# A change to a kernel

A Trainium2 kernel in raw Bass. Each change is traced through the code before it is run; then its result is given, and at the end why.

## The inputs

From the reference program:

~~~python
D_MODEL = 1024
BATCH = 1
SEQ = 1024
DEPTH = 2
DEC_BATCH = 8
DEC_SEQ = 1
PAST_LEN = 2048
PAGE_SIZE = 128
N_MIXERS = 2
HEAD_DIM = 64
RWKV_HEADS = D_MODEL // HEAD_DIM
DECAY_LORA = 64
AAA_LORA = 64
GATE_LORA = 128
N_MIX_VEC = 6
ATT_HEADS = D_MODEL // HEAD_DIM
KV_HEADS = 4
GROUP = ATT_HEADS // KV_HEADS
WINDOW = 128
ATT_BLOCK = 128
ROPE_DIM = HEAD_DIM // 4
ROPE_THETA = 500000.0
D_FF = 4 * D_MODEL
N_RWKV = (DEPTH + N_MIXERS - 1) // N_MIXERS
N_ATTN = DEPTH // N_MIXERS
NORM_EPS = 1e-6
LNX_EPS = 64e-5
N_ADA = 6
kernel_name = 'rwkv7_swa_sink_hybrid_decode_step'
~~~

The reference program's inputs, by name, type and shape:

~~~text
x_prompt: float32 [1, 1024, 1024]
x_sample: float32 [8, 1, 1024]
c_prompt: float32 [1, 1024]
c_sample: float32 [8, 1024]
state_wkv: float32 [1, 8, 16, 64, 64]
state_shift: float32 [1, 8, 1024]
cache_k: float32 [1, 8, 128, 4, 64]
cache_v: float32 [1, 8, 128, 4, 64]
norm1_g: float32 [2, 1024]
norm2_g: float32 [2, 1024]
ada_w: float32 [2, 1024, 6144]
ada_b: float32 [2, 6144]
mlp_up: float32 [2, 1024, 4096]
mlp_down: float32 [2, 4096, 1024]
final_g: float32 [1024]
rw_mix: float32 [1, 6, 1024]
rw_wr: float32 [1, 1024, 1024]
rw_wk: float32 [1, 1024, 1024]
rw_wv: float32 [1, 1024, 1024]
rw_wo: float32 [1, 1024, 1024]
rw_w0: float32 [1, 1024]
rw_w1: float32 [1, 1024, 64]
rw_w2: float32 [1, 64, 1024]
rw_a0: float32 [1, 1024]
rw_a1: float32 [1, 1024, 64]
rw_a2: float32 [1, 64, 1024]
rw_g1: float32 [1, 1024, 128]
rw_g2: float32 [1, 128, 1024]
rw_kk: float32 [1, 1024]
rw_ka: float32 [1, 1024]
rw_rk: float32 [1, 16, 64]
rw_lnx_g: float32 [1, 1024]
rw_lnx_b: float32 [1, 1024]
at_wqkv: float32 [1, 1024, 1536]
at_bqkv: float32 [1, 1536]
at_wo: float32 [1, 1024, 1024]
at_sink: float32 [1, 16]
~~~

## The kernel

This version passes the check below. Parts that the changes do not touch are left out, as marked.

~~~python
from contextlib import ExitStack, contextmanager
import numpy as np
import concourse.bass as bass
from concourse import mybir
F32 = mybir.dt.float32
F32R = mybir.dt.float32r
ALU = mybir.AluOpType
ACT = mybir.ActivationFunctionType
AX = mybir.AxisListType.X
D = 1024
DB = D // 128
SEQ = 1024
DEC = 8
NV = 1 + DEC
# ... lines 15 to 78 left out
    def __init__(self, eng, sem, per=0, i=0, base=0):
        self.eng, self.sem, self.n = eng, sem, 0
# ... lines 81 to 88 left out
        self.sems.append(self.nc.alloc_semaphore(name=name))
# ... lines 90 to 101 left out
def build(nc, io):
    with ExitStack() as root:
# ... lines 104 to 111 left out
        net.gain = sb("gain", [128, 4, DB, NV])
# ... lines 113 to 125 left out
        with ExitStack() as high:
# ... lines 127 to 129 left out
            net.raw = high.enter_context(nc.sbuf_tensor("raw", [128, 2, DB, 128], F32))
            with ExitStack() as first:
                net.raw2 = first.enter_context(nc.sbuf_tensor("raw2", [128, 2, DB, 128], F32))
            net.wL = high.enter_context(nc.sbuf_tensor("wL", [128, 2, DB, 128], F32R))
        net.early = lambda q: [net.shared[:, (3 * q + i) * TT:(3 * q + i + 1) * TT] for i in range(3)]
        with ExitStack() as rwkv:
# ... lines 136 to 138 left out
            with ExitStack() as mixed:
# ... lines 140 to 146 left out
                with ExitStack() as lora:
                    with ExitStack() as first:
                        net.kraw = first.enter_context(nc.sbuf_tensor("kvr_raw", [128, 2, DB, 128], F32))
                        net.kwH, net.kwL = (first.enter_context(nc.sbuf_tensor(f"kvr_w{n}", [128, 2, DB, 128], F32R)) for n in "HL")
                    net.lwH, net.lwL = (lora.enter_context(nc.sbuf_tensor(f"lora_w{n}", [128, 2, DB, LORA], F32R)) for n in "HL")
                    with ExitStack() as first:
                        net.s_lateS = nc.alloc_semaphore(name="late_shift")
                        net.X = first.enter_context(nc.sbuf_tensor("X0", [128, DB, TOK], F32))
# ... lines 155 to 173 left out
        with ExitStack() as plain:
            one = [plain.enter_context(nc.sbuf_tensor(f"one{n}", [128, DB, TOK], F32R)) for n in "HL"]
# ... lines 176 to 188 left out
    at = CONST_AT[name]
# ... lines 190 to 195 left out
        sem = lambda name: net.semaphore(f"{tag}_{name}")
        self.ring = ctx.enter_context(nc.sbuf_tensor(f"{tag}_ring", [128, slots, self.GROUP], F32)) if ring is None else ring
        self.strips = [ctx.enter_context(nc.sbuf_tensor(f"{tag}_strip{i}", [128, 512], F32))[:] for i in range(strips)] if strip is None else [strip]
        self.acc = ctx.enter_context(nc.psum_tensor(f"{tag}_acc", [128, 512], F32)) if acc is None else acc
# ... lines 200 to 233 left out
    at = PARAM_AT["ada_b"] + first
# ... lines 235 to 239 left out
    at = PARAM_AT[("norm1_g", "norm2_g")[slot % 2]] + DB * layer
# ... lines 241 to 243 left out
    at = (layer * N_ADA + part) * DB
    return net.mod[:, at:at + DB, :]
def panel_of(w, m):
    return w[:, bass.ds(m, 128)].rearrange("(k p) m -> p k m", p=128)
# ... lines 248 to 250 left out
        first = [(0, 0), (0, 1), (1, 0), (1, 1), (0, 2), (1, 2)] if g == 0 else [(j, t) for j in range(2) for t in range(NT)]
# ... lines 252 to 259 left out
def stage_tail(net, layer):
    nc, io = net.nc, net.io
    up, down = io["mlp_up"][layer], io["mlp_down"][layer]
    wo = io["rw_wo"][0] if layer == 0 else io["at_wo"][0]
    gates = {"o": mod_part(net, layer, 2), "d": mod_part(net, layer, 5)}
    X, HH, HL, GH, GL, raw, wH, wL = net.X, net.HH, net.HL, net.GH, net.GL, net.raw, net.wH, net.wL
# ... lines 266 to 279 left out
    for u, (kind, p, _) in enumerate(order):
# ... lines 281 to 285 left out
    PROMPT = TT - DEC
# ... lines 287 to 292 left out
    with ExitStack() as ctx:
        def sb(name, shape, dt=F32):
            return ctx.enter_context(nc.sbuf_tensor(f"t{layer}_{name}", shape, dt))
        def sem(name):
            return net.semaphore(f"t{layer}_{name}")
# ... lines 298 to 305 left out
        acc = [bank(f"acc{i}") for i in range(4)]
        spare = [bank(f"spare{i}") for i in range(4)]
# ... lines 308 to 310 left out
        s_high, s_low, s_done, s_add, s_smp = sem("high"), sem("low"), sem("done"), sem("add"), sem("smp")
        s_g, s_gh, s_gl = sem("g"), sem("gh"), sem("gl")
        s_relu = sem("relu")
        s_sq, s_first, s_sum, s_one, s_mean, s_root, s_rs = sem("sq"), sem("first"), sem("sum"), sem("one"), sem("mean"), sem("root"), sem("rs")
        s_xn, s_xs, s_xs2, s_aff, s_nh, s_nl = sem("xn"), sem("xs"), sem("xs2"), sem("aff"), sem("nh"), sem("nl")
# ... lines 316 to 545 left out
        def _(act):
# ... lines 547 to 595 left out
            def affine(q):
# ... lines 597 to 599 left out
                gain, shift = (net.param[:, PARAM_AT[x] + b:PARAM_AT[x] + b + 1] for x in ("rw_lnx_g", "rw_lnx_b"))
# ... lines 601 to 707 left out
        def _(dve):
# ... lines 709 to 784 left out
            def squared(i):
                x = gsq[:, i % 3, :]
                dve.wait_ge(s_relu, i + 1)
                dve.tensor_tensor(x, x, x, ALU.mult).then_inc(s_g, 1)
# ... lines 789 to 893 left out
            else:
                for i in range(5, len(TILES)):
# ... lines 896 to 906 stand in the diff
    return [(j, ps, pairs[r - 1] if r else None) for r, (j, ps) in enumerate(pairs)]
def ranges_of(ps):
    return [(t * TT, (t + 1) * TT) for t in range(NT)] if len(ps) == 2 else [(q * TQ, (q + 1) * TQ) for q in (2 * ps[0], 2 * ps[0] + 1)]
def stage_last(net):
    nc, io = net.nc, net.io
    layer = 1
    up, down, wo = io["mlp_up"][layer], io["mlp_down"][layer], io["at_wo"][0]
    gates = {"o": mod_part(net, layer, 2), "d": mod_part(net, layer, 5)}
    gain, shift = net.gain[:, 2 * layer + 1], mod_part(net, layer, 3)
    X, raw, wH, wL, shared = net.X, net.raw, net.wH, net.wL, net.shared
    rounds = mlp_rounds()
    R = len(rounds)
    jobs = [("o", m, q) for q in range(4) for m in range(DB)]
    weights, ends, mids, mid_bank = [], {}, [], {}
    def add_down(r, pair, ps, wide):
        spans = ranges_of(ps)
        for i in range(4):
            weights.append(("d", r, i))
        units = [(m, s) for s in spans for m in range(DB)] if wide else [(m, s) for m in range(DB) for s in spans]
        for n, (m, s) in enumerate(units):
# ... lines 927 to 932 stand in the diff
            for p in ps:
                ends["p", r, name] = len(jobs)
                jobs.append(("p", r, name, p))
        at = len(jobs)
        if mid:
            add_down(r, *mid, False)
# ... lines 939 to 949 stand in the diff
    job_at = {what: u for u, what in enumerate(jobs)}
# ... lines 951 to 955 left out
    for what in jobs:
        added.append((added[-1] if added else 0) + (what[0] in "od"))
    turn, before, piece_at = {}, {}, {}
    for r, (_, ps, _) in enumerate(rounds):
# ... lines 960 to 984 stand in the diff
        s += k
    step_of = {i: (a, z) for i, a, z in step_at.values()}
    with ExitStack() as ctx:
        def sb(name, shape, dt=F32):
            return ctx.enter_context(nc.sbuf_tensor(f"t1_{name}", shape, dt))
        def sem(name):
            return net.semaphore(f"t1_{name}")
        def bank(name):
            return ctx.enter_context(nc.psum_tensor(f"t1_{name}", [128, 512], F32))
        with ExitStack() as under:
            area32 = [under.enter_context(nc.sbuf_tensor(f"t1_plain{i}", [128, n * TQ], F32)) for i, n in enumerate((56, 56, 20))]
        area = [sb(f"area{i}", [128, n * TQ], F32R) for i, n in enumerate((56, 56, 20))]
# ... lines 997 to 1003 stand in the diff
        tmp = [[shared[:, (4 * p + k) * TQ:(4 * p + k + 1) * TQ] for k in range(4)] for p in range(2)]
        sq, rs, sums = tmp[1][0], tmp[1][1:3], [tmp[0][0], tmp[1][3]]
        def pieces(at, of=area):
            return of[at // 56][:, at % 56 * TQ:(at % 56 + 1) * TQ]
        def combined(p, c, i, low, of=area):
# ... lines 1009 to 1012 left out
        def prepared_place(q, k, low):
            n = 8 * low + k
# ... lines 1015 to 1020 stand in the diff
            return combined(p, c, i, 1, area32)
        G = [area[2][:, 8 * low * TQ:(8 + 8 * low) * TQ].rearrange("p (k t) -> p k t", k=2) for low in range(2)]
        spare_units = area32[2][:, 16 * TQ:16 * TQ + 1024]
# ... lines 1024 to 1029 left out
        def wo_place(m):
            if m < 2:
                return [x[:, m] for x in (wH, wL)]
            at = 8 * TQ + (m - 2) * 2048
            return [area[1][:, at + 1024 * low:at + 1024 * low + 1024].rearrange("p (k m) -> p k m", k=DB) for low in range(2)]
# ... lines 1035 to 1041 stand in the diff
        s_sq, s_first, s_sum, s_one, s_mean, s_root, s_rs = sem("sq"), sem("first"), sem("sum"), sem("one"), sem("mean"), sem("root"), sem("rs")
        s_xn, s_xs, s_xs2, s_aff = sem("xn"), sem("xs"), sem("xs2"), sem("aff")
        s_t, s_ch, s_cl = sem("t"), sem("ch"), sem("cl")
        s_p1, s_r11, s_u2, s_u3, s_c22, s_c21, s_c12 = sem("p1"), sem("r11"), sem("u2"), sem("u3"), sem("c22"), sem("c21"), sem("c12")
        s_relu, s_g, s_gh, s_gl = sem("relu"), sem("g"), sem("gh"), sem("gl")
        s_fg, s_ft, s_fsq, s_fm, s_froot, s_finv, s_fy = sem("fg"), sem("ft"), sem("fsq"), sem("fm"), sem("froot"), sem("finv"), sem("fy")
        s_fout = [sem("fout0"), sem("fout1")]
        net.retire()
        block = ctx.enter_context(nc.Block())
# ... lines 1051 to 1058 stand in the diff
            def load_up(r, half, second):
                n = 2 * half + second
                if r:
                    sp.wait_ge(s_low, weight_at["p", r - 1, ("P7", "P3", "P5", "P4")[n]] + 1)
# ... lines 1063 to 1065 left out
            def load_down(r, i):
                pair = rounds[r - 1][0]
                if i == 0:
                    sp.wait_ge(s_low, weight_at["p", r - 1, "P6"] + 1)
                elif i == 1:
                    if r > 1:
                        sp.wait_ge(s_low, weight_at["d", r - 1, 3] + 1)
                else:
# ... lines 1074 to 1086 stand in the diff
            load_x(2)
            load_x(3)
            sp.wait_ge(s_done, 3 * DB)
# ... lines 1090 to 1102 left out
            for i, (at, n) in enumerate(TILES):
                sp.wait_ge(s_fy, 2 * i + 2)
                to = io["out_y_prompt"][0, at:at + n] if n == 128 else io["out_y_sample"].rearrange("b o d -> (b o) d")
# ... lines 1106 to 1109 left out
        def _(pool):
            def low(w):
                pool.wait_ge(s_high, w + 1)
                high, to = slot(w)
                pool.tensor_tensor(to, raw_unit(unit_of(weights[w])), high.bitcast(F32), ALU.subtract).then_inc(s_low, 1)
            def down_low(r, i):
                low(weight_at["d", r, i])
# ... lines 1117 to 1123 stand in the diff
                pool.wait_ge(s_unit[2], 16 * (r + 1))
                pool.tensor_tensor(q11, q11, q21, ALU.subtract).then_inc(s_wsum, 1)
# ... lines 1126 to 1145 left out
        def _(pe):
            def three(out, high, low, h, l, begin, end):
                pe.matmul(out, high, h, start=begin, stop=False, skip_group_check=True)
                pe.matmul(out, high, l, start=False, stop=False, skip_group_check=True)
                return pe.matmul(out, low, h, start=False, stop=end, skip_group_check=True)
            def projection(u):
# ... lines 1152 to 1160 left out
                ins.then_inc(s_done, 1)
            def mean_square(q):
                pe.wait_ge(s_sum, (q + 1) * (DB - 1))
                if q:
                    pe.wait_ge(s_mean, q)
# ... lines 1166 to 1201 stand in the diff
                    ins = three(out[:, 0:TQ], high[:, i, :], low[:, i, :], combined(p, c, i, 0), combined(p, c, i, 1), fresh and i == 0, i == 3)
                ins.then_inc(s_done, 1)
            def hidden(u):
                _, r, m, _, (a, z) = jobs[u]
                w, n = weight_at["d", r, m // 2], mid_bank[u]
                s, ps = r - 1, rounds[r - 1][1]
                pe.wait_ge(s_low, w + 1)
# ... lines 1209 to 1222 stand in the diff
                pe.wait_ge(s_add, added[mids[R][0] + ((at + n - 1) // TT + 1) * DB - 1])
                if i == 0:
                    pe.wait_ge(s_r11, len(turn))
                if i >= 2:
                    pe.wait_ge(s_fy, 2 * i - 2)
                for h in range(2):
                    to = spare[2 * (i % 2) + h][:].rearrange("p (q c) -> p q c", q=4)
                    for q in range(4):
                        ins = pe.transpose(to[0:n, q, :], X[:, 4 * h + q, at:at + n], ident)
# ... lines 1232 to 1250 left out
                finish(i)
        @block.scalar
# ... lines 1253 to 1260 stand in the diff
                    act.wait_ge(s_done, u + 1)
                    if what[0] == "d":
                        act.wait_ge(s_unit[4 + what[2] % 2], 16 * (2 * (what[1] - 1) + what[2] // 2 + 1))
                    elif what[2] in ("P1", "P2", "P4"):
                        act.wait_ge(s_unit[UNIT[what[2]]], 16 * (what[1] + 1))
                    else:
                        act.wait_ge(s_wsum, 4 * what[1] + ("P7", "P5", "P6", "P3").index(what[2]) + 1)
                    act.activation(slot(w)[0], raw_unit(unit_of(what)), ACT.Copy).then_inc(s_high, 1)
# ... lines 1269 to 1272 left out
            def square(u, m, q):
# ... lines 1274 to 1278 left out
                else:
                    if q * (DB - 1) + m > 1:
                        act.wait_ge(s_sum, q * (DB - 1) + m - 1)
                    act.activation(sq, X[:, m, quarter[q]], ACT.Square).then_inc(s_sq, 1)
            def roots(q):
                act.wait_ge(s_mean, q + 1)
                act.activation(rs[q % 2], rs[q % 2], ACT.Sqrt).then_inc(s_root, 1)
            def normed(q, k):
                b, n = ORDER[k], TQ if q < 3 else PROMPT
                x = plain_place(q, b)[:, 0:n]
                act.wait_ge(s_xn, q * DB + k + 1)
# ... lines 1290 to 1301 stand in the diff
                    act.wait_ge(s_done, 4 * DB)
                act.activation(combined(p, c, i, 0), combined(p, c, i, 1, area32), ACT.Copy).then_inc(s_ch, 1)
            def fill(r, x, n=0):
# ... lines 1305 to 1337 stand in the diff
                if i == 0:
                    act.wait_ge(s_gl, PIECES)
                if i >= 2:
                    act.wait_ge(s_fm, 2 * i - 2)
                for h in range(2):
# ... lines 1343 to 1345 left out
                    act.activation(fsq[0:n], spare[2 * s + h][0:n], ACT.Square, accum_out=ss[0:n, s, h:h + 1]).then_inc(s_fsq, 1)
                act.wait_ge(s_fm, 2 * i + 2)
# ... lines 1348 to 1364 stand in the diff
                if q:
# ... lines 1366 to 1399 stand in the diff
                    _, r, m, _, (a, _) = what
                    refill(u)
# ... lines 1402 to 1411 left out
        def _(dve):
            def add_gated(u, out, gate, m, a, z, smps):
                dve.wait_ge(s_done, u + 1)
                e = min(z, SEQ)
                x = X[:, m, a:e]
                ins = dve.scalar_tensor_tensor(out=x, in0=out[:, 0:e - a], scalar=gate[:, m, 0:1], in1=x, op0=ALU.mult, op1=ALU.add)
                if z <= SEQ:
                    ins.then_inc(s_add, 1)
                    return
                dve.wait_ge(s_add, added[u] - 1)
                dve.tensor_tensor(smp[:], out[:, SEQ - a:z - a], gate[:, m, 1:NV], ALU.mult).then_inc(s_smp, 1)
                dve.wait_ge(s_smp, smps)
                dve.tensor_tensor(X[:, m, SEQ:TOK], X[:, m, SEQ:TOK], smp[:], ALU.add).then_inc(s_add, 1)
# ... lines 1425 to 1431 left out
            def mean(q):
                dve.wait_ge(s_one, q + 1)
                dve.tensor_scalar(rs[q % 2], spare[0][:, 0:TQ], 1.0 / D, EPS, ALU.mult, ALU.add).then_inc(s_mean, 1)
# ... lines 1435 to 1437 left out
            def normalise(q, k):
                b = ORDER[k]
                x = plain_place(q, b)
                dve.wait_ge(s_rs, q + 1)
# ... lines 1442 to 1458 stand in the diff
                    ins = dve.tensor_tensor(t3, b22, t3, ALU.subtract)
                elif j == 2:
                    dve.wait_ge(s_t, n - 1)
                    ins = dve.tensor_tensor(t2, b22, t1, ALU.subtract)
                else:
                    dve.wait_ge(s_t, n)
                    ins = dve.tensor_tensor(t4, b21, t2, ALU.subtract)
                ins.then_inc(s_t, 1)
            def combined_low(n):
                p, c, i = n // 28, n % 28 // 4, n % 4
                high, low = combined(p, c, i, 0), combined(p, c, i, 1)
                dve.wait_ge(s_ch, n + 1)
                dve.wait_ge(s_t, 16 * (p + 1))
                dve.tensor_tensor(low, combined(p, c, i, 1, area32), high.bitcast(F32), ALU.subtract).then_inc(s_cl, 1)
            def prepared_low(q, b):
                dve.wait_ge(s_ph, q * DB + b + 1)
                dve.tensor_tensor(prepared_place(q, b, 1), X[:, b, quarter[q]], prepared_place(q, b, 0).bitcast(F32), ALU.subtract).then_inc(s_pl, 1)
            def fill(r, x, n=0):
# ... lines 1477 to 1514 stand in the diff
                dve.wait_ge(s_fsq, 2 * i + 2)
# ... lines 1516 to 1535 left out
            smps = 0
            for u in range(4 * DB):
# ... lines 1538 to 1552 left out
                if q:
                    for k in SPREAD.get(m, ()):
# ... lines 1555 to 1600 stand in the diff
                        if t == 1 and m in (2, 5):
# ... lines 1602 to 1613 left out
        self.eng, self.sem, self.n = eng, sem, 0
# ... lines 1615 to 1622 left out
def stage_front(net):
    nc, io = net.nc, net.io
    X, hx = net.X, net.hx
    with ExitStack() as ctx:
        def sb(name, shape, dt=F32):
            return ctx.enter_context(nc.sbuf_tensor(f"f_{name}", shape, dt))
        def sem(name):
            return net.semaphore(f"f_{name}")
# ... lines 1631 to 1638 left out
        s_const, s_param, s_c, s_xs, s_shift, s_w = sem("const"), sem("param"), sem("c"), sem("xs"), sem("shift"), sem("w")
# ... lines 1640 to 1644 left out
        s_xn, s_pad0, s_gain, s_smp, s_hA, s_hD, s_hi, s_lo, s_pad = sem("xn"), sem("pad0"), sem("gain"), sem("smp"), sem("hA"), sem("hD"), sem("hi"), sem("lo"), sem("pad")
# ... lines 1646 to 1651 left out
        shift = mod_part(net, 0, 0)
        gain = net.gain[:, 0]
# ... lines 1654 to 1698 left out
        def _(pe):
            def turn(what):
# ... lines 1701 to 1917 left out
        self.net, self.which, self.places = net, which, places
        sem = lambda name: net.semaphore(f"{tag}_{name}")
# ... lines 1920 to 1923 left out
        at = DB * self.which[q // DB] + q % DB
# ... lines 1925 to 1934 left out
        at = PARAM_AT["rw_mix"]
# ... lines 1936 to 1950 left out
        def sem(name):
            return net.semaphore(f"lora_{name}")
# ... lines 1953 to 1957 left out
        acc = ctx.enter_context(nc.psum_tensor("lora_accg", [128, NT, 512], F32))
        ps = ctx.enter_context(nc.psum_tensor("lora_ps", [128, NT, 512], F32))
# ... lines 1960 to 2042 left out
            def second(b):
                pe.wait_ge(s_w2, 64)
                pe.wait_ge(s_in, 2 * NT)
                for n in range(NT):
                    q, t = b * NT + n, slice(n * TT, (n + 1) * TT)
                    if q >= 2:
                        pe.wait_ge(s_ow, q - 1)
                    pe.matmul(bank_w(q), w2[0:64, b * 128:(b + 1) * 128], inner[0:64, t], start=True, stop=True).then_inc(s_pw, 1)
                    if q >= 2:
                        pe.wait_ge(s_oa, q - 1)
                    pe.matmul(bank_a(q), w2[64:128, b * 128:(b + 1) * 128], inner[64:128, t], start=True, stop=True, tile_position=(64, 0)).then_inc(s_pa, 1)
# ... lines 2054 to 2184 left out
        def sem(name):
            return net.semaphore(f"kvr_{name}")
        xm = sb("xm", [128, 3, TOK])
        raw, wH, wL = net.kraw, net.kwH, net.kwL
# ... lines 2189 to 2200 left out
        ZX, tmp, T11 = carve(0, 4160, 2), carve(8320, 480, 2), carve(8320, 32, 128)
# ... lines 2202 to 2207 left out
        acc = ctx.enter_context(nc.psum_tensor("kvr_acc", [128, NT, 512], F32))
        ps = ctx.enter_context(nc.psum_tensor("kvr_ps", [128, NT, 512], F32))
# ... lines 2210 to 2213 left out
        s_high, s_low, s_done, s_free, s_freeR, s_used = sem("high"), sem("low"), sem("done"), sem("free"), sem("freeR"), sem("used")
# ... lines 2215 to 2798 left out
        sem = lambda name: net.semaphore(f"step_{name}")
# ... lines 2800 to 2855 left out
        y, sq, one, two = self.y[:], self.t1[:].rearrange("p r d -> p (r d)")[:, 0:HD], self.sa[:, 0:1], self.sa[:, 1:2]
# ... lines 2857 to 2888 left out
        def sem(name):
            return net.semaphore(f"c_{name}")
# ... lines 2891 to 2901 left out
        sb("first", [128, DB * 4 * C + 2 * DB * HD])
# ... lines 2903 to 2930 left out
        at = lambda h: slice(64 * h, 64 * h + 64)
# ... lines 2932 to 3237 left out
        def sem(name):
            return net.semaphore(f"a_{name}")
        X, HH, HL, raw, wH, wL = net.X, net.HH, net.HL, net.raw, net.wH, net.wL
# ... lines 3241 to 3248 left out
        ST, PTs, R, diag = sb("ST", [128, 128]), sb("PTs", [128, 128]), sb("R", [128, WIN + 1]), sb("diag", [128, 128])
# ... lines 3250 to 3256 left out
        acc = ctx.enter_context(nc.psum_tensor("a_acc", [128, 512], F32))
# ... lines 3258 to 3261 left out
        s_raw, s_high, s_low, s_done, s_q = [sem("raw0"), sem("raw1")], sem("high"), sem("low"), sem("done"), sem("q")
# ... lines 3263 to 3269 left out
        at = PARAM_AT["at_bqkv"]
# ... lines 3271 to 3688 left out
~~~

## The check

Each version is built for the chip and then run in the instruction-level simulator with its race detector on. The run must end, and the outputs must be finite and agree with the reference within bounds. A version can fail by a data race, a semaphore race, a deadlock, NaN or inf, wrong values, a read of memory that it has not written, or a refusal by the build. The simulator fills memory that was never written with NaN and refuses most reads of bytes that still belong to an earlier tile. The race detector takes semaphore waits and drains, with what follows from them, as order. Queue order serves between TensorE's matmuls and transposes, except in the row-tile case below; on another engine it does not order a compute instruction's write after an earlier compute instruction's read, whatever the distance. It also counts as data races, when nothing orders them, two engines on one PSUM bank and 32-partition quadrant, reads included; two matmuls from different row tiles of one tiling mode into one bank and quadrant; and two Pool instructions in which different Q7 cores both read or both write the same 16 partitions, the cores being counted from each operand's start partition. A wait on an engine's compute instruction covers its earlier compute instructions. Most reads of SBUF or PSUM bytes last written under another tensor's name are refused, padding included.

## Change 1, to the kernel above

~~~diff
--- before.py
+++ after.py
@@ -896,11 +896,11 @@
                     tile_mean(i)
                     tile_out(i)
 TQ = TOK // 4
-PROLOGUE = 4
+PROLOGUE = 5
 PAIRS = FF_GROUPS * DB // 2
 FIRST, REST = ("P1", "P2"), ("P6", "P7", "P5", "P4", "P3")
 PRODUCTS = FIRST + REST
-QUADS = ("11", "22", "21", "12")
+BANKS = (0, 2, 1, 3)
 def mlp_rounds():
     half = [[(j, (p,)) for j in range(PROLOGUE)] for p in range(2)]
     pairs = half[0] + half[1] + [(j, (0, 1)) for j in range(PROLOGUE, PAIRS)]
@@ -927,6 +927,21 @@
             mid_bank[len(jobs)] = n
             ends["d", r, m // 2] = len(jobs)
             jobs.append(("d", r, m, pair, s))
+    def rest_of(r):
+        if len(rounds[r][1]) == 1:
+            return [(name, rounds[r][1][0]) for name in REST]
+        if r < R - 1:
+            return [(name, p) for name in REST[:3] for p in range(2)] + [(name, p) for p in range(2) for name in REST[3:]]
+        return [("P6", 0), ("P6", 1), ("P7", 0), ("P5", 0), ("P7", 1), ("P4", 0), ("P3", 0), ("P5", 1), ("P4", 1), ("P3", 1)]
+    def lows_at(r, name, p):
+        ps = rounds[r][1]
+        if name == "P6" and p == ps[0]:
+            return [(x, "11") for x in ps]
+        if len(ps) == 1:
+            return {"P4": [(p, "22")], "P3": [(p, "21"), (p, "12")]}.get(name, [])
+        if r < R - 1:
+            return {("P4", 0): [(0, "22"), (1, "22")], ("P3", 0): [(0, "21")], ("P4", 1): [(0, "12")], ("P3", 1): [(1, "21"), (1, "12")]}.get((name, p), [])
+        return {("P7", 1): [(0, "22")], ("P3", 0): [(0, "21")], ("P5", 1): [(0, "12")], ("P4", 1): [(1, "22")], ("P3", 1): [(1, "21"), (1, "12")]}.get((name, p), [])
     for r, (pair, ps, mid) in enumerate(rounds):
         for name in FIRST:
             weights.append(("p", r, name))
@@ -939,11 +954,9 @@
         mids.append((at, len(jobs)))
         for name in REST:
             weights.append(("p", r, name))
-        for names in [(name,) for name in REST[:3]] + [REST[3:]]:
-            for p in ps:
-                for name in names:
-                    ends["p", r, name] = len(jobs)
-                    jobs.append(("p", r, name, p))
+        for name, p in rest_of(r):
+            ends["p", r, name] = len(jobs)
+            jobs.append(("p", r, name, p))
     mids.append((len(jobs), len(jobs) + NT * DB))
     add_down(R, rounds[-1][0], (0, 1), True)
     weight_at = {what: w for w, what in enumerate(weights)}
@@ -960,25 +973,23 @@
         for p in ps:
             before[r, p] = max((s for s in range(r) if p in rounds[s][1]), default=None)
             turn[r, p] = len(turn)
-        for quad in QUADS[:2]:
-            for p in ps:
-                piece_at[r, p, quad] = len(piece_at)
-        for p in ps:
-            for quad in QUADS[2:]:
-                piece_at[r, p, quad] = len(piece_at)
+        for name, p in rest_of(r):
+            for x, quad in lows_at(r, name, p):
+                piece_at[r, x, quad] = len(piece_at)
     PIECES = len(piece_at)
-    relu_at = {}
-    for (_, _, quad), n in piece_at.items():
-        relu_at[n] = relu_at.get(n - 1, 0) + (quad != "11")
+    HALVES = 2 * PROLOGUE
     quarter = [slice(q * TQ, (q + 1) * TQ) for q in range(4)]
     PROMPT = TQ - DEC
     ORDER = (0, 4, 1, 5, 2, 6, 3, 7)
     SPREAD = {1: (0,), 2: (1, 2), 3: (3,), 4: (4,), 5: (5,), 6: (6,), 7: (7,)}
     SUMS = {(2, 3): (0, 2), (2, 4): (2, 4), (2, 5): (4, 7), (2, 6): (7, 10), (2, 7): (10, 12), (3, 0): (12, 16)}
-    LATER = 8 + 16 + 28
+    LOWS = {(3, m): (2 * m - 2, 2 * m) for m in range(1, DB)}
+    LOWS_FIRST = {"P1": (14, 20), "P2": (20, 24), "P6": (24, 28)}
+    NORM, SUM = 8, 12
+    LATER = SUM + 16 + 28
     fills = []
-    for r in range(PROLOGUE):
-        fills += [(r, "d", n, 1) for n in range(1, 2 * DB, 2) if r] + [(r, x, 0, n) for x, n in (("P6", 2 if r else 0), ("P7", 2), ("P5", 2), ("P3", 3))]
+    for r in range(1, PROLOGUE):
+        fills += [(r, "d", n, 1) for n in range(1, 2 * DB, 2)] + [(r, x, 0, 2) for x in ("P6", "P7", "P5")]
     step_at, s = {}, 0
     for i, (r, x, n, k) in enumerate(fills):
         step_at[r, x, n] = (i, min(s, LATER), min(s + k, LATER))
@@ -997,7 +1008,6 @@
         smp, ss, root = sb("smp", [128, DEC]), sb("ss", [128, 2, 2]), sb("root", [128, 2])
         acc = [bank(f"acc{i}") for i in range(4)]
         spare = [bank(f"spare{i}") for i in range(4)]
-        lead = spare[1:3]
         TILES = [(i * 128, 128) for i in range(SEQ // 128)] + [(SEQ, DEC)]
         ident, ones = c_(net, "ident"), c_(net, "ones")
         fg, fsq = shared[:, 0:D], shared[:, D:D + 512]
@@ -1015,6 +1025,25 @@
             if q % 2 == 0:
                 return pieces(56 + n if n < 8 else 120 + n if n < 12 else 100 + n)
             return pieces(116 + n if n < 12 else 36 + n)
+        def panel_raw(m):
+            if m < 4:
+                return raw[:, m % 2]
+            at = 8 * TQ + (m - 4) * 1024
+            return area32[0][:, at:at + 1024].rearrange("p (k m) -> p k m", k=DB)
+        def samples_place(g):
+            at = 8 * (3, 6)[g] + 4
+            return area32[1][:, at * TQ:(at + 4) * TQ].rearrange("p (b t) -> p b t", b=4)[:, :, PROMPT:TQ]
+        def lead(r, p):
+            return spare[1 + p] if r >= HALVES else spare[1]
+        def second(r, p):
+            return spare[3 * p] if r >= HALVES else spare[2]
+        def bank_of(r, name, p):
+            if r >= HALVES:
+                return p if name in ("P6", "P7", "P4") else 2 + p
+            return {"P6": 0, "P7": 1, "P5": 2, "P4": 3, "P3": 2}[name]
+        def tile_of(r, p, quad):
+            places = {"11": 1, "22": 3, "21": 0, "12": 2} if r >= HALVES else {"11": 1, "22": 0, "21": 3, "12": 2}
+            return tmp[p][places[quad]]
         def plain_place(q, b):
             i, p = b % 4, q // 2
             c = (0, 1)[b // 4] if q % 2 == 0 else (3, 6)[b // 4]
@@ -1035,7 +1064,7 @@
         UNIT = {"P1": 0, "P2": 1, "P6": 4, "P7": 0, "P5": 2, "P4": 3, "P3": 1}
         def unit_of(what):
             return 4 + what[2] % 2 if what[0] == "d" else UNIT[what[2]]
-        s_oraw, s_ohigh, s_olow = [sem("oraw0"), sem("oraw1")], sem("ohigh"), sem("olow")
+        s_oraw, s_ohigh, s_olow = [sem(f"oraw{m}") for m in range(4, DB)], sem("ohigh"), sem("olow")
         s_unit, s_high, s_low, s_wsum = [sem(f"unit{n}") for n in range(6)], sem("high"), sem("low"), sem("wsum")
         s_done, s_add, s_smp, s_x = sem("done"), sem("add"), sem("smp"), [sem(f"x{q}") for q in range(4)]
         s_ph, s_pl = sem("ph"), sem("pl")
@@ -1051,8 +1080,7 @@
         @block.sync
         def _(sp):
             def out_panel(m):
-                sp.wait_ge(s_olow, m - 3)
-                sp.dma_start(raw[:, m % 2], panel_of(wo, m * 128)).then_inc(s_oraw[m % 2], 16)
+                sp.dma_start(panel_raw(m), panel_of(wo, m * 128)).then_inc(s_oraw[m - 4], 16)
             def load_x(q):
                 sp.wait_ge(s_pl, (q + 1) * DB)
                 sp.dma_start(X[:, :, quarter[q]], net.x_saved[:, :, quarter[q]]).then_inc(s_x[q], 16)
@@ -1074,13 +1102,11 @@
                     sp.wait_ge(s_low, weight_at["d", r, i - 2] + 1)
                 w = down[2 * pair * 128:(2 * pair + 2) * 128, i * 256:(i + 1) * 256].rearrange("(k p) m -> p k m", p=128)
                 sp.dma_start(raw_unit(4 + i % 2).rearrange("p (k m) -> p k m", k=2), w).then_inc(s_unit[4 + i % 2], 16)
-            out_panel(4)
-            out_panel(5)
+            for m in range(4, DB):
+                out_panel(m)
             load_x(0)
-            out_panel(6)
-            out_panel(7)
             load_x(1)
-            sp.wait_ge(s_olow, 6)
+            sp.wait_ge(s_olow, 2)
             for half in range(2):
                 for second in range(2):
                     load_up(0, half, second)
@@ -1117,7 +1143,7 @@
             for m in range(2, DB):
                 pool.wait_ge(s_ohigh, m - 1)
                 high, to = wo_place(m)
-                pool.tensor_tensor(to, raw[:, m % 2], high.bitcast(F32), ALU.subtract).then_inc(s_olow, 1)
+                pool.tensor_tensor(to, panel_raw(m), high.bitcast(F32), ALU.subtract).then_inc(s_olow, 1)
             q11, q12, q21, q22, extra = (raw_unit(n) for n in range(5))
             for r, (_, _, mid) in enumerate(rounds):
                 low(weight_at["p", r, "P1"])
@@ -1166,36 +1192,36 @@
                 pe.matmul(spare[0][:, 0:TQ], ones, sums[q % 2], start=True, stop=True).then_inc(s_one, 1)
             def bank_free(r, n):
                 at, end = mids[r]
-                busy = [u for u in range(at, end) if mid_bank[u] % 4 == n]
+                busy = [u for u in range(at, end) if BANKS[mid_bank[u] % 4] == n]
                 pe.wait_ge(s_add, added[busy[-1]] if busy else 3 * DB + 5 + n)
             def product(u):
                 _, r, name, p = jobs[u]
                 w, n, c = weight_at["p", r, name], turn[r, p], PRODUCTS.index(name)
+                ps = rounds[r][1]
+                half = r < HALVES
                 pe.wait_ge(s_low, w + 1)
                 if name == "P1":
-                    out = lead[p]
-                    if before[r, p] is not None:
-                        pe.wait_ge(s_r11, turn[before[r, p], p] + 1)
+                    out = lead(r, p)
+                    if r:
+                        pe.wait_ge(s_p1, turn[before[r, p], p] + 1 if r > HALVES else turn[r, ps[0]])
                 elif name == "P2":
-                    out = lead[p]
-                    pe.wait_ge(s_p1, n + 1)
-                elif name == "P6":
-                    out = acc[p]
-                    bank_free(r, p)
-                elif name == "P7":
-                    out = acc[p]
-                    pe.wait_ge(s_u2, n + 1)
-                elif name == "P5":
-                    out = acc[2 + p]
-                    bank_free(r, 2 + p)
-                elif name == "P4":
-                    out = acc[p]
-                    pe.wait_ge(s_u3, n + 1)
+                    out = second(r, p)
+                    if r:
+                        pe.wait_ge(s_r11, turn[before[r, p], p] + 1 if r > HALVES else turn[r, ps[0]])
+                    if r == HALVES:
+                        pe.wait_ge(s_mean, 4)
                 else:
-                    out = acc[2 + p]
-                    pe.wait_ge(s_c22, n + 1)
+                    out = acc[bank_of(r, name, p)]
+                    if name in ("P6", "P5") or half and name in ("P7", "P4"):
+                        bank_free(r, bank_of(r, name, p))
+                    elif name == "P7":
+                        pe.wait_ge(s_u2, n + 1)
+                    elif name == "P4":
+                        pe.wait_ge(s_u3, n + 1)
+                    else:
+                        pe.wait_ge(s_c22, n + 1)
                 high, low = (x.rearrange("p (k m) -> p k m", k=4) for x in slot(w))
-                fresh = name in ("P1", "P6", "P5")
+                fresh = name in ("P1", "P2", "P6", "P5") or half and name in ("P7", "P4")
                 for i in range(4):
                     if r in (0, PROLOGUE):
                         pe.wait_ge(s_cl, 28 * p + 4 * c + i + 1)
@@ -1209,14 +1235,13 @@
                 blocks = range(a // TQ, (z - 1) // TQ + 1)
                 pe.wait_ge(s_gl, max(piece_at[s, q // 2, x] for q in blocks for x in (("11", "21"), ("12", "22"))[q % 2]) + 1)
                 if n < 4:
-                    pe.wait_ge(s_c21, turn[s, ps[-1]] + 1)
-                    pe.wait_ge(s_c12, turn[s, ps[-1]] + 1)
+                    pe.wait_ge((s_c21, s_c12)[n % 2], turn[s, ps[0] if n < 2 else ps[-1]] + 1)
                     pe.wait_ge(s_add, added[mids[r][0] - 1])
                 else:
                     pe.wait_ge(s_add, added[u - 4])
                 high, low = (x.rearrange("p (k m) -> p k m", k=2)[:, :, m % 2 * 128:m % 2 * 128 + 128] for x in slot(w))
                 for k in range(2):
-                    ins = three(acc[n % 4][:, 0:z - a], high[:, k, :], low[:, k, :], G[0][:, k, a:z], G[1][:, k, a:z], k == 0, k == 1)
+                    ins = three(acc[BANKS[n % 4]][:, 0:z - a], high[:, k, :], low[:, k, :], G[0][:, k, a:z], G[1][:, k, a:z], k == 0, k == 1)
                 ins.then_inc(s_done, 1)
             def finish(i):
                 at, n = TILES[i]
@@ -1253,8 +1278,8 @@
         def _(act):
             def out_high(m):
                 if m >= 4:
-                    act.wait_ge(s_oraw[m % 2], 16 * ((m - 4) // 2 + 1))
-                act.activation(wo_place(m)[0], raw[:, m % 2], ACT.Copy).then_inc(s_ohigh, 1)
+                    act.wait_ge(s_oraw[m - 4], 16)
+                act.activation(wo_place(m)[0], panel_raw(m), ACT.Copy).then_inc(s_ohigh, 1)
             def refill(u):
                 for w in refill_at.get(u, ()):
                     what = weights[w]
@@ -1290,12 +1315,14 @@
                 act.activation(x, x, ACT.Identity, bias=shift[:, b, 0:1], scale=gain[:, b, 0:1]).then_inc(s_aff, 1)
             def combined_high(n):
                 p, c, i = n // 28, n % 28 // 4, n % 4
+                if n == 0:
+                    act.wait_ge(s_olow, DB - 2)
                 if c < 2:
                     act.wait_ge(s_aff, (2 * p + 1) * DB)
                 elif c == 6:
                     act.wait_ge(s_aff, (2 * p + 2) * DB)
                     if p:
-                        act.wait_ge(s_xs2, DB)
+                        act.wait_ge(s_xs2, 2)
                 else:
                     act.wait_ge(s_t, 16 * p + 4 * i + (3, 2, 1, 4)[c - 2])
                 if p or c == 6:
@@ -1305,33 +1332,28 @@
                 if (r, x, n) in step_at:
                     i, a, z = step_at[r, x, n]
                     for s in range(a, z):
-                        if s < DB:
+                        if s < NORM:
                             normed(3, s)
                     for s in range(*step_of.get(i + 1, (0, 0))):
-                        if s >= 24:
-                            combined_high(28 + s - 24)
-            def piece_high(r, p, quad):
-                k, q, n = int(quad[0]) - 1, 2 * p + int(quad[1]) - 1, piece_at[r, p, quad]
-                x = tmp[p][{"11": 1, "22": 3, "21": 0, "12": 2}[quad]]
-                if quad == "11":
-                    act.wait_ge(s_r11, turn[r, p] + 1)
-                else:
-                    act.wait_ge({"22": s_c22, "21": s_c21, "12": s_c12}[quad], turn[r, p] + 1)
-                    act.activation(x, x, ACT.Relu).then_inc(s_relu, 1)
-                    act.wait_ge(s_relu, relu_at[n])
-                act.activation(x, x, ACT.Square).then_inc(s_g, 1)
-                act.wait_ge(s_g, n + 1)
-                act.activation(G[0][:, k, quarter[q]], x, ACT.Copy).then_inc(s_gh, 1)
+                        if s >= SUM + 16:
+                            combined_high(28 + s - SUM - 16)
             def first_copy(u):
                 _, r, _, p = jobs[u]
                 act.wait_ge(s_done, u + 1)
                 if before[r, p] is not None:
-                    act.wait_ge(s_gl, piece_at[before[r, p], p, "21"] + 1)
-                act.activation(tmp[p][0], lead[p][:, 0:TQ], ACT.Copy).then_inc(s_p1, 1)
-            def first_relu(u):
-                _, r, _, p = jobs[u]
-                act.wait_ge(s_done, u + 1)
-                act.activation(tmp[p][1], lead[p][:, 0:TQ], ACT.Relu).then_inc(s_r11, 1)
+                    s = before[r, p]
+                    act.wait_ge(s_gl, piece_at[s, p, "21" if s >= HALVES else "22"] + 1)
+                act.activation(tmp[p][0], lead(r, p)[:, 0:TQ], ACT.Copy).then_inc(s_p1, 1)
+            def squared(r, p, quad):
+                n, x = piece_at[r, p, quad], tile_of(r, p, quad)
+                act.wait_ge({"11": s_r11, "22": s_c22, "21": s_c21, "12": s_c12}[quad], turn[r, p] + 1)
+                act.activation(x, x, ACT.Relu).then_inc(s_relu, 1)
+                act.wait_ge(s_relu, n + 1)
+                act.activation(x, x, ACT.Square).then_inc(s_g, 1)
+            def piece_high(r, p, quad):
+                k, q, n = int(quad[0]) - 1, 2 * p + int(quad[1]) - 1, piece_at[r, p, quad]
+                act.wait_ge(s_g, n + 1)
+                act.activation(G[0][:, k, quarter[q]], tile_of(r, p, quad), ACT.Copy).then_inc(s_gh, 1)
             def tile(i):
                 at, n = TILES[i]
                 s = i % 2
@@ -1348,17 +1370,14 @@
                 act.activation(root[0:n, s:s + 1], root[0:n, s:s + 1], ACT.Sqrt).then_inc(s_froot, 1)
             for b in range(DB):
                 prepare(0, b)
-            out_high(2)
-            out_high(3)
+            for m in range(2, DB):
+                out_high(m)
             for u in range(4 * DB):
                 _, m, q = jobs[u]
                 if q < 3:
                     prepare(q + 1, m)
-                if q == 0 and m < 4:
-                    out_high(4 + m)
-                if q == 3:
-                    for n in range(3 * m, 3 * m + 3):
-                        combined_high(n)
+                for n in range(*LOWS.get((q, m), (0, 0))):
+                    combined_high(n)
                 square(u, m, q)
                 if q and m == 0:
                     roots(q - 1)
@@ -1366,34 +1385,32 @@
                     for k in SPREAD.get(m, ()):
                         normed(q - 1, k)
                 refill(u)
-            for n in range(24, 28):
-                combined_high(n)
             for u in range(4 * DB, len(jobs)):
                 what = jobs[u]
                 if what[0] == "p":
                     _, r, name, p = what
                     ps = rounds[r][1]
-                    if name == "P1":
-                        first_copy(u)
-                        if r and p == ps[0]:
-                            piece_high(r - 1, rounds[r - 1][1][-1], "12")
-                    if name == "P2":
-                        first_relu(u)
-                    if name == "P6" and p == ps[-1]:
+                    if r == 0:
+                        for n in range(*LOWS_FIRST.get(name, (0, 0))):
+                            combined_high(n)
+                    if name == "P6" and p == ps[0]:
                         at, end = mids[r]
                         act.wait_ge(s_done, end if end > at else 4 * DB)
                         for x in ps:
                             piece_high(r, x, "11")
                         if r == 0:
                             roots(3)
-                    if name == "P5" and p == ps[-1]:
-                        for x in ps:
-                            piece_high(r, x, "22")
-                    if name == "P4":
-                        piece_high(r, p, "21")
-                    if name == "P3" and (p != ps[-1] or r == R - 1):
-                        piece_high(r, p, "12")
-                    refill(u)
+                    if name == "P1":
+                        first_copy(u)
+                    if name != "P3":
+                        refill(u)
+                    quad = {"P2": "11", "P5": "22", "P4": "21", "P3": "12"}.get(name)
+                    if quad:
+                        squared(r, p, quad)
+                    if quad and quad != "11":
+                        piece_high(r, p, quad)
+                    if name == "P3":
+                        refill(u)
                     if p == ps[-1]:
                         fill(r, name)
                 else:
@@ -1442,17 +1459,22 @@
                 if q >= 2:
                     dve.wait_ge(s_done, (q + 1) * DB)
                 dve.tensor_tensor(x, X[:, b, quarter[q]], rs[q % 2], ALU.mult).then_inc(s_xn, 1)
-                if q == 3:
-                    dve.wait_ge(s_xn, q * DB + k + 1)
-                    dve.tensor_tensor(x[:, PROMPT:TQ], x[:, PROMPT:TQ], gain[:, b, 1:NV], ALU.mult).then_inc(s_xs, 1)
-                    dve.wait_ge(s_xs, k + 1)
-                    dve.tensor_tensor(x[:, PROMPT:TQ], x[:, PROMPT:TQ], shift[:, b, 1:NV], ALU.add).then_inc(s_xs2, 1)
+            def samples_gain(g):
+                dve.wait_ge(s_xn, 4 * DB)
+                x = samples_place(g)
+                dve.tensor_tensor(x, x, gain[:, 4 * g:4 * g + 4, 1:NV], ALU.mult).then_inc(s_xs, 1)
+            def samples_shift(g):
+                dve.wait_ge(s_xs, g + 1)
+                x = samples_place(g)
+                dve.tensor_tensor(x, x, shift[:, 4 * g:4 * g + 4, 1:NV], ALU.add).then_inc(s_xs2, 1)
             def token_sum(n):
                 p, i, j = n // 16, n % 16 // 4, n % 4
                 b11, b21, t2, t3, t1, t4, b22 = (combined(p, c, i, 1, area32) for c in range(7))
                 dve.wait_ge(s_aff, (2 * p + 1) * DB + 2 * i + 2)
+                if n == 0:
+                    dve.wait_ge(s_olow, DB - 2)
                 if p:
-                    dve.wait_ge(s_xs2, 2 * i + 2)
+                    dve.wait_ge(s_xs2, 2)
                 if j == 0:
                     ins = dve.tensor_tensor(t1, t3, b11, ALU.subtract)
                 elif j == 1:
@@ -1477,38 +1499,43 @@
                 if (r, x, n) in step_at:
                     _, a, z = step_at[r, x, n]
                     for s in range(a, z):
-                        if s < DB:
+                        if s < NORM:
                             normalise(3, s)
-                        elif s < 24:
-                            token_sum(16 + s - DB)
+                        elif s < NORM + 2:
+                            samples_gain(s - NORM)
+                        elif s < SUM:
+                            samples_shift(s - NORM - 2)
+                        elif s < SUM + 16:
+                            token_sum(16 + s - SUM)
                         else:
-                            combined_low(28 + s - 24)
+                            combined_low(28 + s - SUM - 16)
             def piece_low(r, p, quad):
                 k, q = int(quad[0]) - 1, 2 * p + int(quad[1]) - 1
                 dve.wait_ge(s_gh, piece_at[r, p, quad] + 1)
-                dve.tensor_tensor(G[1][:, k, quarter[q]], tmp[p][{"11": 1, "22": 3, "21": 0, "12": 2}[quad]], G[0][:, k, quarter[q]].bitcast(F32), ALU.subtract).then_inc(s_gl, 1)
-            def after_p6(u):
-                _, r, _, p = jobs[u]
+                dve.tensor_tensor(G[1][:, k, quarter[q]], tile_of(r, p, quad), G[0][:, k, quarter[q]].bitcast(F32), ALU.subtract).then_inc(s_gl, 1)
+            def after(u):
+                _, r, name, p = jobs[u]
+                n, t, half = turn[r, p], tmp[p], r < HALVES
+                first = t[0]
                 dve.wait_ge(s_done, u + 1)
-                dve.wait_ge(s_p1, turn[r, p] + 1)
-                dve.tensor_tensor(tmp[p][2], acc[p][:, 0:TQ], tmp[p][0], ALU.add).then_inc(s_u2, 1)
-            def after_p7(u):
-                _, r, _, p = jobs[u]
-                dve.wait_ge(s_done, u + 1)
-                dve.tensor_tensor(tmp[p][3], acc[p][:, 0:TQ], tmp[p][0], ALU.add).then_inc(s_u3, 1)
-            def after_p5(u):
-                _, r, _, p = jobs[u]
-                dve.wait_ge(s_done, u + 1)
-                dve.wait_ge(s_u3, turn[r, p] + 1)
-                dve.tensor_tensor(tmp[p][3], acc[2 + p][:, 0:TQ], tmp[p][3], ALU.add).then_inc(s_c22, 1)
-            def after_p4(u):
-                _, r, _, p = jobs[u]
-                dve.wait_ge(s_done, u + 1)
-                dve.tensor_tensor(tmp[p][0], acc[p][:, 0:TQ], tmp[p][0], ALU.add).then_inc(s_c21, 1)
-            def after_p3(u):
-                _, r, _, p = jobs[u]
-                dve.wait_ge(s_done, u + 1)
-                dve.tensor_tensor(tmp[p][2], acc[2 + p][:, 0:TQ], tmp[p][2], ALU.add).then_inc(s_c12, 1)
+                if name == "P2":
+                    dve.wait_ge(s_p1, n + 1)
+                    dve.tensor_tensor(t[1], second(r, p)[:, 0:TQ], first, ALU.add).then_inc(s_r11, 1)
+                    return
+                new = acc[bank_of(r, name, p)][:, 0:TQ]
+                if name == "P6":
+                    dve.tensor_tensor(t[2], new, first, ALU.add).then_inc(s_u2, 1)
+                elif name == "P7":
+                    if half:
+                        dve.wait_ge(s_u2, n + 1)
+                    dve.tensor_tensor(t[3], new, t[2] if half else first, ALU.add).then_inc(s_u3, 1)
+                elif name == "P5":
+                    dve.wait_ge(s_u3, n + 1)
+                    dve.tensor_tensor(t[0] if half else t[3], new, t[3], ALU.add).then_inc(s_c22, 1)
+                elif name == "P4":
+                    dve.tensor_tensor(t[3] if half else t[0], new, t[3] if half else first, ALU.add).then_inc(s_c21, 1)
+                elif name == "P3":
+                    dve.tensor_tensor(t[2], new, t[2], ALU.add).then_inc(s_c12, 1)
             def tile_mean(i):
                 s, n = i % 2, TILES[i][1]
                 m = root[0:n, s:s + 1]
@@ -1555,46 +1582,35 @@
                         normalise(q - 1, k)
                 for n in range(*SUMS.get((q, m), (0, 0))):
                     token_sum(n)
-                if q == 3:
-                    for n in range(3 * m, 3 * m + 3):
-                        combined_low(n)
+                for n in range(*LOWS.get((q, m), (0, 0))):
+                    combined_low(n)
             add_square(3, DB - 1)
-            for n in range(24, 28):
-                combined_low(n)
             for u in range(4 * DB, len(jobs)):
                 what = jobs[u]
                 if what[0] == "p":
                     _, r, name, p = what
                     ps = rounds[r][1]
                     if name == "P6":
-                        after_p6(u)
-                        if r == 0:
+                        for x, quad in lows_at(r, name, p):
+                            piece_low(r, x, quad)
+                    if name != "P1":
+                        after(u)
+                    if r == 0:
+                        for n in range(*LOWS_FIRST.get(name, (0, 0))):
+                            combined_low(n)
+                        if name == "P6":
                             mean(3)
-                    if name == "P7":
-                        if p == ps[0]:
-                            for x in ps:
-                                piece_low(r, x, "11")
-                        after_p7(u)
-                        if r == 0:
+                        if name == "P5":
                             inverse(3)
-                    if name == "P5":
-                        after_p5(u)
-                        if p == ps[-1]:
-                            for x in ps:
-                                piece_low(r, x, "22")
-                    if name == "P4":
-                        after_p4(u)
-                    if name == "P3":
-                        piece_low(r, p, "21")
-                        after_p3(u)
+                    if name != "P6":
+                        for x, quad in lows_at(r, name, p):
+                            piece_low(r, x, quad)
                     if p == ps[-1]:
                         fill(r, name)
-                    if name == "P3":
-                        piece_low(r, p, "12")
                 else:
                     _, r, m, _, (a, z) = what
                     smps += z > SEQ
-                    add_gated(u, acc[mid_bank[u] % 4], gates["d"], m, a, z, smps)
+                    add_gated(u, acc[BANKS[mid_bank[u] % 4]], gates["d"], m, a, z, smps)
                     fill(r, "d", mid_bank[u])
                     if r == R:
                         t = a // TT
~~~

### Trace

1. Hunks in order.
 - PROLOGUE goes 4→5; QUADS is dropped; BANKS=(0,2,1,3) is added.
 - `rest_of` and `lows_at` are new and set the job order of REST and `piece_at`.
 - `relu_at` is removed. HALVES=10, LOWS, LOWS_FIRST, NORM=8 and SUM=12 are added, LATER becomes 56, and fills start at r=1.
 - `lead` becomes a function. `panel_raw`, `samples_place`, `second`, `bank_of` and `tile_of` are new.
 - `s_oraw` grows to four semaphores, and the wo panels 4..7 load at once, 6 and 7 into area32[0].
 - PE: `product` and `hidden` get new waits and banks.
 - ACT: `piece_high` is split into `squared` and `piece_high`. DVE: one `after`, batched sample gain and shift.

2. Rounds. half[0] has 5 rounds with ps (0,), half[1] has 5 with ps (1,), then pairs. So rounds 0..9 are halves and HALVES=10 matches. `turn` is r for halves; from round 10 it is 10+2(r-10)+p. For r=10, before[10,0]=4 and before[10,1]=9.

3. Half algebra. P1 goes to spare[1], P2 to spare[2] fresh; tmp0=P1, tmp1=P1+P2 (11). P6: t2=P6+P1 (u2). P7: t3=P7+u2 (u3). P5: t0=P5+u3 (c22), and `tile_of` gives 22→0. P4: t3=P4+u3 (c21), 21→3. P3: t2=P3+u2. In the full rounds, P7 accumulates on acc (P6+P7)+P1=u3, then P4 on top gives P6+P7+P4+P1=c21, with P5 + u3=c22. In halves c21=u3+P4 and c22=u3+P5, the same. For c12, the full form has acc[2+p]=P5+P3 and adds t2=u2, so c12=u2+P5+P3. The half form needs P5 too: bank_of gives P5 bank 2 and P3 bank 2, and `fresh` excludes P3, so P3 accumulates on P5. Consistent.

4. Half hazards. P5 writes t0, whose P1 copy was read by after P2, P6 on DVE; the same engine needs a write after read ordered. after(P6) signals s_u2, and after(P7) waits s_u2 n+1, so P5's write, after s_u3's wait, is ordered. P4 writes t3 in place; P5 read t3 earlier. Is DVE's P4 write ordered after P5's read? P4 has no explicit wait beyond s_done. For halves lows_at gives P4 → piece_low 22, but that comes after `after(P4)`. Does s_done of P4's job imply c22? PE P4 in a half waits `bank_free`, not s_c22. P3 follows P4. So t3 read by P5 and written by P4 on DVE needs a path. DVE waits between: inside a half with r>=1, fill(r,"P5") may bring waits, but r=0 has none of them, only `combined_low` of LOWS_FIRST, which has no P5 entry, and `inverse(3)`, whose left-out lines presumably wait on s_root.

5. For r=0 the DVE sequence is after(P5), inverse(3), then after(P4). Job order in r=0 is P6,P7,P5,P4,P3. PE waits for P4: s_low of its weight, which pool makes after s_high. ACT's refill at u of P5 precedes `squared(r,p,"22")`, which waits s_c22. ACT refills before squared when name is not P3, so the P4 weight (already prepared earlier by several slots) gives no path. The s_c22 signal goes to ACT `squared` at P5, and ACT's later work is refill(P4). P4's product does not wait for it.

6. Could P4 on PE wait on something DVE did after P5? bank_free(0,3): mids[0] is empty, so it waits s_add 3*8+5+3=32, which are old adds. s_cl waits for r=0: 28p+4c+i+1 with c for P4=PRODUCTS.index=5, so 24; those lows are combined_low at P2 (20..24), earlier. So P4's s_done gives no link to after(P5). In rounds ≥1 the same: s_low only and bank_free by `added`, earlier adds.

7. Does DVE itself pass something between? `inverse(3)` in r=0 waits on s_root for 4, from ACT roots(3) at P6, before c22. In round r≥1 fill("P5") has DVE steps of token_sum or combined_low, whose waits are on s_aff, s_xs2, s_t and s_ch. A wait on a DVE-signalled semaphore covers earlier DVE instructions, but only up to that increment. For example token_sum(17), in round 1, then after(P4) waits only s_done. Steps saturate at 56; the fills per round are 8 "d" plus 3×2=14 in rounds 1..4, 56 total, so they reach only round 4. Rounds 5..9 have no steps at all: after(P5) then after(P4) directly.

8. Exact pair: after(P5) writes t0 and reads t3, incrementing s_c22; after(P4) reads t3 and writes t3 after s_done only. Same engine, write after earlier read. The check says queue order outside TensorE does not order a write after an earlier read. P4's write to t3 therefore needs a wait covering after(P5).

9. Compare the former version: P5 wrote t3 in place; after_p4 wrote t0, last read by after_p7, ordered by after_p5's s_u3 wait. after_p3 writes t2: its last reader was none but its own. So the old code had each covered. In the full rounds of the new code P4 writes t0, read by P7, covered by the s_u3 wait at P5.

10. Test for a hidden link through ACT. In rounds 5..9, P4's weight high must be copied by ACT no later than the P5 iteration's `refill(u)`, which precedes `squared(r, p, "22")` with its s_c22 wait; Pool's low waits only s_high and weight data. PE's `c22` wait is on P3, after P4. `lows_at` for P5 in a half is empty, so no `piece_low` stands between. No link exists; the pair is unordered under the stated rule, in every half round without fill steps.

11. Other places, briefly. t0 of the next round: `first_copy` waits s_gl of "22" in the previous half round, which covers piece_low 22 reading t0. For r=10, s=4 or 9, both halves, also "22". t3 at the next P7: `wait_ge(s_u2, n+1)` covers the previous piece_low 21. Those close.

12. PSUM. P1 in a half waits s_p1 turn, i.e. the previous copy from spare[1]; P2 waits s_r11 for spare[2]. For r=10, second is spare[0] and spare[3]; s_mean 4 covers the mean's read of spare[0]. lead(10,1)=spare[2] waits s_p1 ≥ turn[10,0]=10, which covers only copies; spare[2]'s last reader is DVE P2 of round 9, s_r11=10. PE's P1 of p=1 follows P2 or P1 in FIRST order; the printed lines do not show whether P2 of p=0 precedes, but P6 of round 9 onward waits (P3 waits s_c22 ≥ 10) come after DVE's round 9 P2, so it is ordered.

13. Bank order of halves: P3 waits s_c22 n+1 before writing bank 2 that DVE read. P4 goes to bank 3, free by `bank_free`. Closes.

14. Weighing: the c22 read of tmp[p][3] against the c21 in-place write of the same tile on VectorE has no covering wait, and it happens on every schedule in rounds 5..9. The Trainium skill's VectorE page likewise says the per-op DRAIN is not a data fence, though it measures only read after write. Nothing earlier appears to fail. The expectation is a reported data race.

Verdict before the run: it fails with a data race (chance of passing: 14 in 100).

### Result

The version passed the check. It also gave the right result on a Trainium2 chip.

## Why change 1 passed

A near version was refused by the build:

~~~text
AssertionError: tensor_tensor: in0 and in1 cannot both be in PSUM; an instruction reads at most one non-scalar input from PSUM (copy one to SBUF first)
  line 185, in build: stage_last(net)
  line 1423, in stage_last: @block.vector
  line 1591, in _: after(u)
  line 1517, in after: dve.tensor_tensor(t[1], second(r, p)[:, 0:TQ], first, ALU.add).then_inc(s_r11, 1)
~~~

From that version to this one (the hunks that bear on the fault; one other is left out):

~~~diff
--- before.py
+++ after.py
@@ -1072,5 +1072,5 @@
         s_xn, s_xs, s_xs2, s_aff = sem("xn"), sem("xs"), sem("xs2"), sem("aff")
         s_t, s_ch, s_cl = sem("t"), sem("ch"), sem("cl")
-        s_r11, s_u2, s_u3, s_c22, s_c21, s_c12 = sem("r11"), sem("u2"), sem("u3"), sem("c22"), sem("c21"), sem("c12")
+        s_p1, s_r11, s_u2, s_u3, s_c22, s_c21, s_c12 = sem("p1"), sem("r11"), sem("u2"), sem("u3"), sem("c22"), sem("c21"), sem("c12")
         s_relu, s_g, s_gh, s_gl = sem("relu"), sem("g"), sem("gh"), sem("gl")
         s_fg, s_ft, s_fsq, s_fm, s_froot, s_finv, s_fy = sem("fg"), sem("ft"), sem("fsq"), sem("fm"), sem("froot"), sem("finv"), sem("fy")
@@ -1203,14 +1203,10 @@
                 if name == "P1":
                     out = lead(r, p)
-                    if r > HALVES:
-                        pe.wait_ge(s_c21, turn[before[r, p], p] + 1)
-                    elif r:
-                        pe.wait_ge(s_u2, turn[r, ps[0]])
+                    if r:
+                        pe.wait_ge(s_p1, turn[before[r, p], p] + 1 if r > HALVES else turn[r, ps[0]])
                 elif name == "P2":
                     out = second(r, p)
-                    if r > HALVES:
-                        pe.wait_ge(s_r11, turn[before[r, p], p] + 1)
-                    elif r:
-                        pe.wait_ge(s_r11, turn[r, ps[0]])
+                    if r:
+                        pe.wait_ge(s_r11, turn[before[r, p], p] + 1 if r > HALVES else turn[r, ps[0]])
                     if r == HALVES:
                         pe.wait_ge(s_mean, 4)
@@ -1342,4 +1338,11 @@
                         if s >= SUM + 16:
                             combined_high(28 + s - SUM - 16)
+            def first_copy(u):
+                _, r, _, p = jobs[u]
+                act.wait_ge(s_done, u + 1)
+                if before[r, p] is not None:
+                    s = before[r, p]
+                    act.wait_ge(s_gl, piece_at[s, p, "21" if s >= HALVES else "22"] + 1)
+                act.activation(tmp[p][0], lead(r, p)[:, 0:TQ], ACT.Copy).then_inc(s_p1, 1)
             def squared(r, p, quad):
                 n, x = piece_at[r, p, quad], tile_of(r, p, quad)
@@ -1398,4 +1401,6 @@
                         if r == 0:
                             roots(3)
+                    if name == "P1":
+                        first_copy(u)
                     if name != "P3":
                         refill(u)
@@ -1512,7 +1517,8 @@
                 _, r, name, p = jobs[u]
                 n, t, half = turn[r, p], tmp[p], r < HALVES
-                first = lead(r, p)[:, 0:TQ]
+                first = t[0]
                 dve.wait_ge(s_done, u + 1)
                 if name == "P2":
+                    dve.wait_ge(s_p1, n + 1)
                     dve.tensor_tensor(t[1], second(r, p)[:, 0:TQ], first, ALU.add).then_inc(s_r11, 1)
                     return
~~~

The easiest break is the number of PSUM operands in the rewritten `after`. P2 now has its own bank, so 11 is the sum of two PSUM results. The near version had `first = lead(r, p)[:, 0:TQ]` and passed it beside `second(r, p)[:, 0:TQ]`. The build refused that add: at most one non-scalar input may come from PSUM. The rule comes from the message; the Trainium skill's PSUM page says such a second input reads as zeros on trn2.

Here `first_copy` moves P1 to `tmp[p][0]`, `first = t[0]` reads it from SBUF, and every add in `after` has one PSUM input. `dve.wait_ge(s_p1, n + 1)` orders the copy before its first use. PE waits on `s_p1` before the next P1 reuses the lead bank, and on `s_r11` before the next P2 reuses its own bank. In half rounds `tile_of` puts 22 in tile 0, so `first_copy` waits for the previous half's "22" low part, or "21" after a full round.

One pair stays open: P5 reads `t[3]` and P4 then writes it, in half rounds without fill steps. In the half rounds without fill steps no printed wait joins them, yet simulator and chip accepted the version. Why the detector was silent is not shown.

The trace in hindsight. Step 14 and the verdict went wrong. They took P5's read and P4's write of `t[3]`, `t[3] if half else t[0]`, as a race that the check would report. The search for a wait in steps 8 and 10 was accurate on the printed lines, and the missing wait does not depend on the schedule, but the run reported nothing. Step 1 misplaced two panels: `panel_raw` puts all of panels 4 to 7 in `area32[0]`, not only 6 and 7. Step 6 missed that `if r in (0, PROLOGUE)` makes round 5 wait on `s_cl` too; those low parts come from the fills of rounds 1 to 4, so the wait adds no link. Step 12 said that the printed lines do not show the order of P1 and P2; the loops over `FIRST` and `ps` put both P1 jobs before either P2, and the `s_c22` wait in round 9 is what orders the bank. The Trainium skill's measurements in step 14 concern read after write and gave no support for this write after read.

No step tested the operands of `dve.tensor_tensor(t[1], second(r, p)[:, 0:TQ], first, ALU.add)`. Steps 3 and 12 followed algebra and banks but not whether `first` lay in SBUF. The printed `first = t[0]` and `first_copy` close that risk.

The reuse of `t[2]` by the next P6 also went unvisited. It is closed in `hidden`, whose `s_gl` wait covers the previous round's "12" before P6.

To carry over. When a change gives two matmul products separate PSUM banks and adds them on VectorE, check that one is first copied to SBUF, and that waits cover the copy's first use and the reuse of its bank and tile.
